# A change to a kernel

A Trainium2 kernel in raw Bass. Each change is traced through the code before it is run; then its result is given, and at the end why.

## The inputs

From the reference program:

~~~python
D_MODEL = 1024
BATCH = 1
SEQ = 256
DEPTH = 2
CHUNK = 64
N_BRANCH = 4
W_BRANCH = 512
LRU_HEADS = 8
LRU_BLOCK = W_BRANCH // LRU_HEADS
LRU_CONV = 4
LRU_C = 8.0
SWA_HEADS = 8
SWA_KV_HEADS = 2
SWA_HEAD_DIM = W_BRANCH // SWA_HEADS
SWA_WINDOW = 128
SWA_PREV_CHUNKS = SWA_WINDOW // CHUNK - 1
ROPE_THETA = 10000.0
MLSTM_HEADS = 4
MLSTM_HEAD_DIM = W_BRANCH // MLSTM_HEADS
CONV_WIDTH = 31
D_FF = 2816
FFN_RESIDUAL = 0.5
PLE_DIM = 256
N_NORMS = 4
LN_EPS = 1e-5
DEEPNORM_ALPHA = (2 * DEPTH) ** 0.25
DEEPNORM_BETA = (8 * DEPTH) ** -0.25
MASK_VALUE = -1e30
_COLS = (W_BRANCH, W_BRANCH,
         SWA_HEADS * SWA_HEAD_DIM, SWA_KV_HEADS * SWA_HEAD_DIM, SWA_KV_HEADS * SWA_HEAD_DIM,
         W_BRANCH, W_BRANCH, W_BRANCH, W_BRANCH, MLSTM_HEADS, MLSTM_HEADS,
         W_BRANCH, W_BRANCH,
         N_BRANCH * D_MODEL)
SPLIT_POINTS = tuple(int(c) for c in np.cumsum(_COLS)[:-1])
N_IN = int(sum(_COLS))
MLSTM_F_COL = SPLIT_POINTS[9]
~~~

## The kernel

This version passes the check below. Parts that the changes do not touch are left out, as marked.

~~~python
from contextlib import ExitStack
import numpy as np
import concourse.bass as bass
from concourse import mybir
F32 = mybir.dt.float32
F32R = mybir.dt.float32r
ALU = mybir.AluOpType
ACT = mybir.ActivationFunctionType
AX_X = mybir.AxisListType.X
P = 128
DEPTH = 2
T = 256
TT = T // P
# ... lines 14 to 17 left out
W = 512
KW = W // P
NB = 4
L = 64
NCH = T // L
# ... lines 23 to 26 left out
ALPHA = float((2 * DEPTH) ** 0.25)
# ... lines 28 to 49 left out
AT_PW = AT_FFN2 + FFN_CHUNKS
AT_PG = AT_PW + 1
CHUNKS = AT_PG + 4
# ... lines 53 to 62 left out
K_ID, K_TRI, K_COS, K_SIN, K_SEL, K_ONE = 0, 128, 256, 512, 768, 896
K_N = K_ONE + 256
# ... lines 65 to 74 left out
def constants():
# ... lines 76 to 83 left out
    for h in range(HEADS_C):
        c[32 * h + h, K_SEL:K_SEL + P] = 1.0
    c[:, K_ONE:] = 1.0
    return c
def build(nc, x, p, ln_g, ln_b, ffn_w_in, ffn_w_out, w_in, b_in, conv_w, conv_b, w_rg, b_rg,
# ... lines 89 to 91 left out
    with ctx:
        def sb(name, shape, dt=F32):
            return ctx.enter_context(nc.sbuf_tensor(name, shape, dt))
        def sem(name):
            return ctx.enter_context(nc.semaphore(name))
        raw = sb("raw", [P, RAWS, SLOT])
        whi = sb("whi", [P, RING, SLOT], F32R)
        wlo = sb("wlo", [P, RING, SLOT], F32R)
        xtok = sb("xtok", [P, TT, D])
        big = sb("big", [P, 2176])
        r = big[:, 0:TT * D].rearrange("p (t d) -> p t d", t=TT)
        gv = sb("gv", [P, D + 8])
        g_bc = gv[:, 0:D]
        b_bc = sb("b_bc", [P, D])
        wide = sb("wide", [P, 2080])
        xT = wide[:, 0:KD * T].rearrange("p (k t) -> p k t", k=KD)
        xhl = sb("xhl", [P, 2, KD, T], F32R)
        xhi, xlo = xhl[:, 0], xhl[:, 1]
        bh = sb("bh", [P, 2 * KW * T], F32R)
        bhi = bh[:, 0:2 * KW * T].rearrange("p (s m t) -> p s m t", s=2, m=KW)
        blo = sb("blo", [P, 2, KW, T], F32R)
        hhi = [bhi[:, 1, 0:2, :], bhi[:, 1, 2:4, :], bhi[:, 0, 2:4, :]]
        hlo = [blo[:, 1, 0:2, :], blo[:, 1, 2:4, :], blo[:, 0, 2:4, :]]
        S = sb("S", [P, 8, 1024])
        kc = sb("kc", [P, K_N])
        pc = sb("pc", [P, DEPTH, PCN])
        w_gates = sb("w_gates", [P, KW, P])
        u_other = sb("u_other", [P, KW, T])
# ... lines 120 to 125 stand in the diff
        sk = sb("sk", [P, 16])
        ifc = sb("ifc", [P, 16])
        row_sets = sb("row_sets", [P, 3, T])
        rows, ifr, ceilings = row_sets[0:4], row_sets[0:16, 0, :], row_sets[:, 1, :]
        rstd = sb("rstd", [P, TT])
        stats = sb("stats", [P, TT, 2, 6])
        mv = sb("mv", [P, TT, 2])
        lam4 = sb("lam4", [P, DEPTH, KW])
        spt = sb("spt", [P, 6, 2 * KW])
        acol = sb("acol", [P, 4, 4])
        emm = sb("emm", [P, 2, 4])
        den = sb("den", [P, 3, 8])
        soft = sb("soft", [P, 5, 16])
        half = sb("half", [P, 1])
        ones_d = sb("ones_d", [P, P])
        gl = big[:, 0:KW * (T + TAPS - 1)].rearrange("p (m t) -> p m t", m=KW)
        yc = big[:, 1144:1144 + 1024].rearrange("p (m t) -> p m t", m=KW)
        axp = wide[:, 0:KW * (T + LTAPS - 1)].rearrange("p (m t) -> p m t", m=KW)
# ... lines 144 to 149 stand in the diff
        E1 = b_bc[:, 0:512].rearrange("p (h t) -> p h t", h=4)
        scT = S[:, 4:6, :].rearrange("p a b -> p (a b)")[:, 0:1536].rearrange("p (h t) -> p h t", h=4)
        qraw = S[:, 6:8, :].rearrange("p a b -> p (a b)")[:, 0:1280].rearrange("p (m t) -> p m t", m=5)
        qrot = S[:, 4:6, :].rearrange("p a b -> p (a b)")[:, 0:1280].rearrange("p (m t) -> p m t", m=5)
        qr = S[:, 2, :].rearrange("p (g c h q) -> p g c h q", g=2, c=NCH, h=2)
        kr = S[:, 3, 0:PAD + T]
# ... lines 156 to 162 stand in the diff
        usum = S[:, 1, 512:1024].rearrange("p (q t) -> p q t", q=2)
        hf = S[:, 1, 0:512].rearrange("p (q t) -> p q t", q=2)
        ps = ctx.enter_context(nc.psum_tensor("ps", [P, 8, 512], F32))
        ident = kc[:, K_ID:K_ID + P]
        def heads_read(a, u):
            return a.rearrange("p (k u m d) -> p u k m d", u=2, m=4, d=64)[:, u]
        def heads_paired(a, u):
            return a.rearrange("p (k m u d) -> p u k m d", u=2, m=4, d=64)[:, u]
        raw_full = [sem(f"raw_full{i}") for i in range(RAWS)]
        a_made = sem("a_made")
        down_done = sem("down_done")
        mix_done = sem("mix_done")
        ifc_made = sem("ifc_made")
        if_T = sem("if_T")
        act_step = sem("act_step")
        ax_made = sem("ax_made")
        bA_made = sem("bA_made")
        bC_made = sem("bC_made")
        bD_made = sem("bD_made")
        bhi_made = sem("bhi_made")
        bk_made = sem("bk_made")
        blo_made = sem("blo_made")
        bq_made = sem("bq_made")
        chunk_used = sem("chunk_used")
        ck_made = sem("ck_made")
        co_made = sem("co_made")
        consts_in = sem("consts_in")
# ... lines 190 to 240 left out
        pb_in = sem("pb_in")
        pg_done = sem("pg_done")
# ... lines 243 to 257 left out
        rows_in = [sem(f"rows_in{l}") for l in range(DEPTH)]
        rows_made = sem("rows_made")
        rstd_made = sem("rstd_made")
        s_done = sem("s_done")
        sc_made = sem("sc_made")
        sgd_made = sem("sgd_made")
        sig_made = sem("sig_made")
        silu_made = sem("silu_made")
        u_made = sem("u_made")
        var_made = sem("var_made")
        vec_step = sem("vec_step")
        vw_made = sem("vw_made")
        whi_made = sem("whi_made")
        wlo_made = sem("wlo_made")
        whi_half = sem("whi_half")
        wif_cast = sem("wif_cast")
        wif_made = sem("wif_made")
        h0_T = sem("h0_T")
        gsum_made = sem("gsum_made")
        x_in = [sem(f"x_in{t}") for t in range(TT)]
        head_in = [sem(f"head_in{i}") for i in range(4)]
        head_hi = sem("head_hi")
        head_lo = sem("head_lo")
        ones_made = sem("ones_made")
        xhat_T = sem("xhat_T")
# ... lines 283 to 288 stand in the diff
        plo = blo[:, 0, 0:2, :]
        block = ctx.enter_context(nc.Block())
        @block.sync
        def _(sp):
            def chunk(c, src, shape, by_rows=False):
                slot = c % RAWS
                if c < 2:
                    dst = raw[:, slot, :].rearrange("p (k u n) -> p k u n", k=4, u=2)
                    for h in range(2):
                        for u in range(2):
                            sp.dma_start(dst[:, 2 * h:2 * h + 2, u], src[:, 2 * h:2 * h + 2, u]).then_inc(head_in[2 * c + h], 16)
                    return
                if c >= RAWS:
                    sp.wait_ge(wlo_made, c - RAWS + 1)
                n = int(np.prod(shape))
                dst = raw[:, slot, 0:n]
                if len(shape) == 2:
                    dst = dst.rearrange("p (k n) -> p k n", k=shape[0])
                elif len(shape) == 3:
                    dst = dst.rearrange("p (k u n) -> p k u n", k=shape[0], u=shape[1])
                for u in range(2):
                    if by_rows:
                        sp.dma_start(dst[64 * u:64 * u + 64], src[u]).then_inc(raw_full[slot], 16)
                        continue
                    a = (slice(None), slice(None), u) if len(shape) == 3 else \
                        (slice(None), slice(u * shape[0] // 2, (u + 1) * shape[0] // 2))
# ... lines 315 to 329 left out
            sp.dma_start(kc[:, K_ID:K_ID + P], consts[:, K_ID:K_ID + P]).then_inc(ident_in, 16)
            sp.dma_start(xtok[:, 0, :], x[0, 0:P, :]).then_inc(x_in[0], 16)
            for l in range(DEPTH):
                base = l * CHUNKS
                ffn(base + AT_FFN1, l, 0)
                for g, off in enumerate(GROUPS):
# ... lines 336 to 339 left out
                    for kk in range(2):
                        chunk(c + kk, tiles(w_in[l], 4 * kk, 4, off, W), (4, W))
                for s in range(8):
                    n, hf_ = ORDER[s // 2], s % 2
                    for kk in range(2):
                        chunk(base + gate_chunk(s, kk), tiles(w_in[l], 4 * kk, 4, GATES + n * D + hf_ * W, W), (4, W))
                    if s == 6:
                        continue
                    for e in (6, 7) if s == 7 else (s,):
                        n, hf_ = ORDER[e // 2], e % 2
                        c = base + branch_chunk(e)
                        if n == 1:
                            heads = w_br[l, n].rearrange("(u m p) n -> u p m n", u=2, p=64)
                            chunk(c, [heads[u, :, :, hf_ * W:hf_ * W + W] for u in range(2)], (4, W), by_rows=True)
                        else:
                            chunk(c, tiles(w_br[l, n], 0, 4, hf_ * W, W), (4, W))
                c = base + AT_OUT
                for kk in range(2):
                    for cg in range(2):
                        chunk(c, tiles(w_out[l], 4 * kk, 4, cg * W, W), (4, W))
# ... lines 360 to 362 left out
                c = base + AT_PG
                for cg in range(2):
                    for kk in range(2):
                        chunk(c, tiles(ple_gate_w[l], 4 * kk, 4, cg * W, W), (4, W))
                        c += 1
            sp.wait_ge(xtok_made, 16 * DEPTH - 2)
            sp.dma_start(out[0, 0:P, :], xtok[:, 0, :]).then_inc(out_done, 16)
            for h in range(2):
                sp.wait_ge(xtok_made, 16 * DEPTH - 1 + h)
                sp.dma_start(out[0, P:T, W * h:W * h + W], xtok[:, 1, W * h:W * h + W]).then_inc(out_done, 16)
            sp.wait_ge(out_done, 48)
        @block.gpsimd
        def _(pool):
# ... lines 376 to 383 left out
            def load_layer(l):
# ... lines 385 to 392 left out
                pool.dma_start(cvb[:, :], b_in[l:l + 1, C_V:C_V + W].to_broadcast([P, W])).then_inc(lay_in, 16)
                pool.dma_start(snk[:, :], sinks[l:l + 1, :].to_broadcast([P, 8])).then_inc(lay_in, 16)
            nc.gpsimd.memset(ones_d[:, :], 1.0 / W).then_inc(ones_made, 1)
            nc.gpsimd.memset(half[:, :], -0.5)
            pool.wait_ge(wlo_made, 10)
            for l in range(DEPTH):
# ... lines 399 to 417 left out
            pool.dma_start(kc[:, K_ID + P:], consts[:, K_ID + P:]).then_inc(consts_in, 16)
            load_gb(0, 0)
            load_layer(0)
            for l in range(DEPTH):
                for i in range(4):
                    nn = 4 * l + i
                    for t in range(TT):
# ... lines 425 to 428 left out
                    if i == 1:
                        pool.dma_start(S[:, 3, 0:512].rearrange("p (t d) -> p t d", t=TT),
                                       p[l, 0].rearrange("(t p) d -> p t d", p=P)).then_inc(p_in, 16)
                        pool.dma_start(S[:, 4, :], ple_gate_b[l:l + 1, :].to_broadcast([P, D])).then_inc(pb_in, 16)
                    if nn < 4 * DEPTH - 1:
                        pool.wait_ge(xtok_made, 4 * (nn + 1))
                        if i == 0:
                            pool.wait_ge(u_made, l + 1)
                            for a in (0, 64):
                                pool.dma_start(u_other[a:a + 64, :, :], s4(1)[64 - a:128 - a, :, :]).then_inc(other_in, 16)
# ... lines 439 to 447 left out
                    if i == 1:
                        if l + 1 < DEPTH:
                            load_layer(l + 1)
        @block.scalar
        def _(act):
# ... lines 453 to 458 left out
            def hi(c, paired=False):
                slot, source = c % RING, c % RAWS
                act.wait_ge(raw_full[source], 32 * ((c + 1) // RAWS))
                if c >= RING:
                    act.wait_ge(chunk_used, c - RING + 1)
                if paired:
                    for u in range(2):
                        nc.scalar.copy(heads_paired(whi[:, slot, :], u), heads_read(raw[:, source, :], u)).then_inc(whi_half, 1)
                else:
                    for u in range(2):
                        half_ = slice(SLOT // 2 * u, SLOT // 2 * (u + 1))
                        nc.scalar.copy(whi[:, slot, half_], raw[:, source, half_]).then_inc(whi_half, 1)
            def his(upto):
                while made[0] < min(upto, DEPTH * CHUNKS):
                    hi(made[0], paired=made[0] % CHUNKS in AT_BQ)
                    made[0] += 1
            def ffn(c0, n0, middle=None):
                for j in range(NFF):
# ... lines 477 to 486 left out
                    if j == 0:
                        act.wait_ge(chunk_used, g + 2)
# ... lines 489 to 492 left out
                    if j == 0:
# ... lines 494 to 497 left out
                        nc.scalar.copy(hhi[0], ps[:, 7, :].rearrange("p (q t) -> p q t", q=2)).then_inc(hhi_made, 1)
                        his(g + RING + 2)
                    else:
                        act.wait_ge(h_made, 2 * n + 2)
                        nc.scalar.copy(hhi[j % HIDS], hf).then_inc(hhi_made, 1)
                        his(g + RING + 2)
            def split_x(n, t):
                for g in range(2):
                    act.wait_ge(xhat_T, 4 * n + 2 * t + g + 1)
                    half_x = ps[:, 2 + 2 * t + g, :].rearrange("p (k t) -> p k t", k=4)
                    nc.scalar.copy(xhi[:, 4 * g:4 * g + 4, P * t:P * t + P], half_x).then_inc(xhi_made, 1)
            def evac(l, dst, func, col, bank, signal, tiles=KW):
                for m in range(tiles):
                    ins = nc.scalar.activation(dst[:, m, :], ps[:, bank + m // 2, 256 * (m % 2):256 * (m % 2) + 256],
                                               func, bias=pc[:, l, col + m:col + m + 1])
                ins.then_inc(signal, 1)
            def flat(bank, n):
                return ps[:, bank:bank + n, :].rearrange("p a b -> p (a b)")
            def head(i):
                act.wait_ge(head_in[i], 32)
                nc.scalar.copy(whi[:, i // 2, 1024 * (i % 2):1024 * (i % 2) + 1024],
# ... lines 519 to 525 left out
            for l in range(DEPTH):
# ... lines 527 to 529 left out
                nc.scalar.copy(wifs[:, :, 0:8], wif[:, :, :]).then_inc(wif_cast, 1)
# ... lines 531 to 534 left out
                if l == 0:
                    act.wait_ge(pc_made, DEPTH)
# ... lines 537 to 539 left out
                def group(g):
                    his(base + AT_IN + 2 * g + RING + 1)
                    act.wait_ge(chunk_used, base + AT_IN + 2 * g + 2)
# ... lines 543 to 545 left out
                nc.scalar.copy(ifr[:, :], ps[0:16, 6, 0:256]).then_inc(ifr_made, 1)
                group(1)
                evac(l, sg, ACT.Sigmoid, bias_col(D_G), 2, sgd_made)
# ... lines 549 to 558 left out
                for h in range(1, 4):
                    nc.scalar.copy(ceilings[32 * h:32 * h + 4, :], ceilings[0:4, :]).then_inc(rows_spread, 1)
# ... lines 561 to 563 left out
                evac(l, s4(3), ACT.Sigmoid, PC_RG, 4, gates_made)
                evac(l, s4(4), ACT.Sigmoid, PC_RG + 4, 6, gates_made)
# ... lines 566 to 581 left out
                nc.scalar.copy(bhi[:, 0, :, :], s4(5)).then_inc(bhi_made, 1)
                group(7)
                evac(l, s4(3), ACT.Sigmoid, bias_col(C_O), 2, co_made)
# ... lines 585 to 587 left out
                act.wait_ge(chunk_used, base + AT_STEP)
# ... lines 589 to 593 left out
                for s in range(8):
                    n = ORDER[s // 2]
                    if s == 4:
                        act.wait_ge(pv_done, l + 1)
                        nc.scalar.copy(bhi[:, 0, :, :].rearrange("p m t -> p (m t)"), flat(4, 2)).then_inc(bhi_made, 1)
# ... lines 599 to 603 left out
                    if s == 6:
# ... lines 605 to 615 left out
                        nc.scalar.copy(bhi[:, 1, :, :], s4(1)).then_inc(bhi_made, 1)
                    act.wait_ge(chunk_used, base + gate_chunk(s, 1) + 1)
# ... lines 618 to 620 left out
                    elif s < 7:
                        act.wait_ge(prod_made, 8 * l + s)
                    if s < 7:
                        evac(l, sg, ACT.Sigmoid, bias_col(GATES + n * D + (s % 2) * W), 0, sig_made)
                    else:
                        evac(l, s4(4), ACT.Sigmoid, bias_col(GATES + n * D + (s % 2) * W), 4, sig_made)
                    if s == 0:
                        act.wait_ge(bC_made, l + 1)
                        nc.scalar.copy(bhi[:, 1, :, :], s4(3)).then_inc(bhi_made, 1)
                    if s == 3:
                        act.wait_ge(p_T, l + 1)
                        for pr in range(2):
                            ins = nc.scalar.copy(S[:, 4 + pr, :], flat(4 + 2 * pr, 2))
                        ins.then_inc(pt_made, 1)
                for h in range(2):
                    act.wait_ge(prod_made, 8 * l + 7 + h)
                    nc.scalar.copy(xhi[:, 4 * h:4 * h + 4, :], merged[:, 4 * h:4 * h + 4, :]).then_inc(mhi_made, 1)
                    his(base + AT_OUT + 3 + h)
                his(base + AT_FFN2 + 2)
                split_x(4 * l + 2, 0)
                his(base + AT_FFN2 + 4)
                split_x(4 * l + 2, 1)
# ... lines 643 to 648 stand in the diff
                his(base + CHUNKS)
                split_x(4 * l + 3, 1)
                for a, (t, c) in enumerate(BY_TOKENS):
                    if a == 2:
# ... lines 653 to 661 stand in the diff
        @block.vector
        def _(dve):
            made = [0]
            step = [0]
            def link(ins):
                step[0] += 1
                ins.then_inc(vec_step, 1)
                dve.wait_ge(vec_step, step[0])
            def lo(c, paired=False):
                slot, source = c % RING, c % RAWS
                for u in range(2):
                    dve.wait_ge(whi_half, 2 * (c - 2) + u + 1)
                    if paired:
                        low, source_, high = [f(a, u) for f, a in ((heads_paired, wlo[:, slot, :]), (heads_read, raw[:, source, :]),
                                                                   (heads_paired, whi[:, slot, :]))]
                    else:
                        half_ = slice(SLOT // 2 * u, SLOT // 2 * (u + 1))
                        low, source_, high = wlo[:, slot, half_], raw[:, source, half_], whi[:, slot, half_]
                    ins = nc.vector.tensor_tensor(low, source_, high.bitcast(F32), ALU.subtract)
                ins.then_inc(wlo_made, 1)
            def los(upto):
                while made[0] < min(upto, DEPTH * CHUNKS):
                    lo(made[0], paired=made[0] % CHUNKS in AT_BQ)
                    made[0] += 1
            def ffn(c0, n0, middle=None):
# ... lines 687 to 692 left out
                def sums(n, q, g):
                    if q == 0:
                        dve.wait_ge(gate0_done, n + 1)
                    else:
                        dve.wait_ge(chunk_used, g + 2)
# ... lines 698 to 706 left out
                for j in range(NFF):
# ... lines 708 to 722 left out
                    nc.vector.tensor_tensor(hlo[j % HIDS], src, hhi[j % HIDS].bitcast(F32),
                                            ALU.subtract).then_inc(hlo_made, 1)
                    los(g + RING + 2)
            def low_x(n, t):
                for g in range(2):
                    dve.wait_ge(xhi_made, 4 * n + 2 * t + g + 1)
                    cols = slice(P * t, P * t + P)
                    nc.vector.tensor_tensor(xlo[:, 4 * g:4 * g + 4, cols],
                                            ps[:, 2 + 2 * t + g, :].rearrange("p (k t) -> p k t", k=4),
                                            xhi[:, 4 * g:4 * g + 4, cols].bitcast(F32), ALU.subtract).then_inc(xlo_made, 1)
            def half_of(a, t, c):
                return a[:, t, W * c:W * c + W]
            def norm(l, i, quarters, following, middle=None):
                nn = 4 * l + i
                last = nn == 4 * DEPTH - 1
                if nn == 0:
                    for t in range(TT):
# ... lines 740 to 742 left out
                def normalise(t):
                    dve.wait_ge(gb_in, 32 * (nn + 1))
                    dve.wait_ge(var_made, 2 * nn + t + 1)
                    for c in range(2):
                        ins = nc.vector.scalar_tensor_tensor(half_of(r, t, c), half_of(r, t, c), mv[:, t, 0:1],
                                                             g_bc[:, W * c:W * c + W], ALU.subtract, ALU.mult)
                        link(ins)
                    dve.wait_ge(rstd_made, 2 * nn + t + 1)
                    for c in range(2):
                        nc.vector.scalar_tensor_tensor(half_of(xtok, t, c), half_of(r, t, c), rstd[:, t:t + 1],
                                                       b_bc[:, W * c:W * c + W], ALU.mult,
                                                       ALU.add).then_inc(xtok_made, 1)
                for a, (t, c, make) in enumerate(quarters):
                    make()
                    ins = nc.vector.bn_stats(stats[:, t, c, :], half_of(r, t, c))
                    if c == 1:
# ... lines 759 to 761 left out
                        if last or (i == 3 and t == 0):
# ... lines 763 to 769 left out
            def ffn_quarters(n, last_chunk):
                def make(a, t, c):
                    if a < 3:
                        dve.wait_ge(down_done, 3 * n + a + 1)
                    else:
                        dve.wait_ge(chunk_used, last_chunk + 1)
# ... lines 776 to 802 left out
            def channel_sum(a, signal):
                pairs = big[:, 0:512].rearrange("p (m t) -> p m t", m=2)
                link(nc.vector.tensor_tensor(pairs, a[:, 0:2, :], a[:, 2:4, :], ALU.add))
                nc.vector.tensor_tensor(csum, pairs[:, 0, :], pairs[:, 1, :], ALU.add).then_inc(signal, 1)
            def branch_low(slot, src, count):
                dve.wait_ge(bhi_made, count)
                nc.vector.tensor_tensor(blo[:, slot, :, :], src, bhi[:, slot, :, :].bitcast(F32),
                                        ALU.subtract).then_inc(blo_made, 1)
            def merged_low(l, h):
                dve.wait_ge(mhi_made, 2 * l + h + 1)
                nc.vector.tensor_tensor(xlo[:, 4 * h:4 * h + 4, :], merged[:, 4 * h:4 * h + 4, :],
                                        xhi[:, 4 * h:4 * h + 4, :].bitcast(F32),
                                        ALU.subtract).then_inc(mlo_made, 1)
            def parameters():
                for l in range(DEPTH):
# ... lines 818 to 821 left out
            def decay_arguments():
                dve.wait_ge(pc_made, DEPTH)
                for l in range(DEPTH):
# ... lines 825 to 828 left out
                    if l + 1 < DEPTH:
# ... lines 830 to 839 left out
            def head_low(i):
# ... lines 841 to 844 left out
                part = slice(1024 * (i % 2), 1024 * (i % 2) + 1024)
                nc.vector.tensor_tensor(wlo[:, i // 2, part], raw[:, i // 2, part], whi[:, i // 2, part].bitcast(F32),
                                        ALU.subtract).then_inc(wlo_made if i % 2 else head_lo, 1)
# ... lines 848 to 853 left out
            for l in range(DEPTH):
# ... lines 855 to 859 left out
                nc.vector.tensor_tensor(wifs[:, :, 8:16], wif[:, :, :], wifs[:, :, 0:8].bitcast(F32),
                                        ALU.subtract).then_inc(wif_made, 1)
# ... lines 862 to 864 left out
                def group(g):
                    los(base + AT_IN + 2 * g + RING + 1)
                    dve.wait_ge(chunk_used, base + AT_IN + 2 * g + 2)
                group(0)
                for t in range(TT):
# ... lines 870 to 883 left out
                ifc2 = ifc[:, :].rearrange("p (t x) -> p t x", t=TT)
                fcol = ifc2[:, :, 4:8]
                f8 = [fg[:, k, :].rearrange("p (t h) -> p t h", t=TT) for k in (0, 4)]
                both = ps[:, 6, 256:288].rearrange("p (t h x) -> p t h x", t=TT, h=2)
                link(nc.vector.tensor_tensor(ifc2, both[:, :, 0], bif[:, :].unsqueeze(1).to_broadcast([P, TT, 8]), ALU.add))
# ... lines 889 to 906 left out
                link(nc.vector.tensor_tensor_scan(cum, kc[0:4, K_ONE:K_ONE + T], ps[0:4, 7, 256:512], 0.0, ALU.mult, ALU.add))
                link(nc.vector.tensor_tensor(rows[:, 0, :], ps[0:4, 7, 0:256], cum, ALU.subtract))
# ... lines 909 to 935 left out
                for h in range(4):
                    mt = ps[:, 4 + h, 256:512]
                    nc.vector.tensor_scalar(E0[:, h, :], mt, acol[:, 0, h:h + 1], 0.0, ALU.subtract, ALU.max)
                    ins = nc.vector.tensor_scalar(E1[:, h, :], mt[:, P:T], acol[:, 1, h:h + 1], 0.0,
                                                  ALU.subtract, ALU.max)
# ... lines 941 to 960 left out
                tri = kc[:, K_TRI:K_TRI + P].unsqueeze(1).to_broadcast([P, 4, P])
# ... lines 962 to 981 left out
                for s in range(8):
                    if s == 1:
                        branch_low(1, s4(3), NB * l + 2)
                        dve.wait_ge(v_turned, l + 1)
                        nc.vector.tensor_copy(vw[:, :, :].rearrange("p c e -> p (c e)"), ps[:, 7, :]).then_inc(vw_made, 1)
                        dve.wait_ge(rot_in, 64 * (l + 1))
                        cos = kc[:, K_COS:K_COS + T].unsqueeze(1)
                        sin = kc[:, K_SIN:K_SIN + T].unsqueeze(1)
# ... lines 990 to 993 left out
                        for g in range(2):
                            a, b = (q[:, 2 * g:2 * g + 2, :].rearrange("p h (c q) -> p c h q", c=NCH) for q in (qraw, qrot))
# ... lines 996 to 999 left out
                    if s == 6:
                        dve.wait_ge(mean_done, l + 1)
                        nc.vector.tensor_tensor(yc, yc, ps[:, 6, 0:256].unsqueeze(1).to_broadcast([P, KW, T]),
                                                ALU.subtract).then_inc(d_made, 1)
# ... lines 1004 to 1027 left out
                    if s == 1:
# ... lines 1029 to 1033 left out
                        for hp in range(2):
                            for u in range(2):
                                a = slice(64 * hp, 64 * hp + 64)
# ... lines 1037 to 1044 left out
                        nc.vector.tensor_tensor(soft[:, 2, :], sk[:, :], soft[:, 1, :], ALU.subtract)
                        nc.vector.tensor_tensor(pf, sf, soft[:, 1, :].unsqueeze(2).to_broadcast([P, 16, P]),
                                                ALU.subtract).then_inc(p_arg, 1)
# ... lines 1048 to 1057 left out
                    for e in (6, 7) if s == 7 else (s,):
                        dve.wait_ge(chunk_used, base + branch_chunk(e) + 1)
# ... lines 1060 to 1063 left out
                        gate = S[:, 4, :] if e == 7 else S[:, 0, :]
                        if e < 2:
                            nc.vector.tensor_tensor(half_m, br, gate, ALU.mult).then_inc(prod_made, 1)
                        else:
                            dve.wait_ge(prod_made, 8 * l + e)
                            link(nc.vector.tensor_tensor(S[:, 3, :], br, gate, ALU.mult))
                            nc.vector.tensor_tensor(half_m, half_m, S[:, 3, :], ALU.add).then_inc(prod_made, 1)
                        if e == 6:
                            merged_low(l, 0)
                            los(base + AT_OUT + 2)
                        if e == 4:
                            conv_taps(l, 8)
                los(base + AT_OUT + 3)
                merged_low(l, 1)
                los(base + AT_FFN2 + 1)
                def mixed(a, t, c):
                    if t == 0:
                        dve.wait_ge(mix_done, 2 * l + c + 1)
                    else:
                        dve.wait_ge(chunk_used, base + AT_FFN2 - 1 + c)
                    residual(t, c, ps[:, 4 + 2 * t + c, :])
                norm(l, 1, [(t, c, lambda a=a, t=t, c=c: mixed(a, t, c)) for a, (t, c) in enumerate(BY_TOKENS)],
                     base + AT_FFN2)
                def embed():
                    pT = S[:, 3, 512:1024]
                    dve.wait_ge(p_turned, l + 1)
                    nc.vector.tensor_copy(pT, ps[:, 6, :]).then_inc(pT_made, 1)
# ... lines 1091 to 1096 stand in the diff
                dve.wait_ge(pb_in, 16 * (l + 1))
                def gate(a):
                    t, c = BY_TOKENS[a]
                    if t == 0:
                        dve.wait_ge(pg_done, 2 * l + c + 1)
                    else:
                        dve.wait_ge(chunk_used, base + AT_PG + 2 * c + 2)
                    nc.vector.tensor_tensor(S[:, 5 + t, W * c:W * c + W], ps[:, 2 + 2 * t + c, :],
                                            S[:, 4, W * c:W * c + W], ALU.add).then_inc(z_made, 1)
# ... lines 1106 to 1112 stand in the diff
                        low_x(4 * l + 4, 0)
                    e = S[:, 5 + t, W * c:W * c + W]
                    dve.wait_ge(zs_made, 4 * l + a + 1)
                    link(nc.vector.tensor_tensor(e, e, ps[:, 6 * t + c, :], ALU.mult))
                    residual(t, c, e)
                norm(l, 3, [(t, c, lambda a=a, t=t, c=c: embedded(a, t, c)) for a, (t, c) in enumerate(BY_TOKENS)],
                     base + CHUNKS)
        @block.tensor
        def _(pe):
            xh, xl = xhi, xlo
            def mm3(dst, a_hi, a_lo, b_hi, b_lo, start, stop):
                nc.tensor.matmul(dst, a_hi, b_hi, start=start, stop=False, skip_group_check=True)
                nc.tensor.matmul(dst, a_hi, b_lo, start=False, stop=False, skip_group_check=True)
                return nc.tensor.matmul(dst, a_lo, b_hi, start=False, stop=stop, skip_group_check=True)
            def weights(c, k, n):
                slot = c % RING
                return [w[:, slot, 0:k * n].rearrange("p (k n) -> p k n", k=k) for w in (whi, wlo)]
            def chunk_ready(c, j=0):
                pe.wait_ge(wlo_made, c + 1 + RING * j)
            def fresh_tokens(c0, t, bank, n, signal=None, between=None):
                for kk in range(2):
                    chunk_ready(c0 + kk)
                    pe.wait_ge(xhi_made, 4 * n + 2 * t + kk + 1)
                    by_whi, by_wlo, by_xlo = token_products(c0, t, bank, kk)
# ... lines 1137 to 1142 left out
                    for k in range(4):
                        ins = by_xlo(k, last=kk == 1 and k == 3)
                    if t == 1:
                        ins.then_inc(chunk_used, 1)
                if signal is not None:
                    ins.then_inc(signal, 1)
            def token_products(c0, t, bank, kk):
                x = slice(P * t, P * t + P)
                w, v = weights(c0 + kk, 4, W)
                def one(a, b, k, first=False, last=False):
                    return nc.tensor.matmul(ps[:, bank, :], a[:, 4 * kk + k, x], b[:, k, :], start=first, stop=last,
                                            skip_group_check=True)
                return (lambda k: one(xh, w, k, first=kk == 0 and k == 0), lambda k, last=False: one(xh, v, k, last=last),
                        lambda k, last=False: one(xl, w, k, last=last))
            def first_tokens(signal, between):
                for kk in range(2):
# ... lines 1159 to 1174 left out
                        pe.wait_ge(xlo_made, 2)
                        by_xlo(0)
                        by_xlo(1)
                        pe.wait_ge(head_lo, 2)
                        by_wlo(0)
                        by_wlo(1)
                        pe.wait_ge(whi_made, 2)
                        by_whi(2)
                        by_whi(3)
                        by_xlo(2)
                        by_xlo(3)
                        between()
                    chunk_ready(kk)
                    by_wlo(2)
                    ins = by_wlo(3, last=kk == 1)
                ins.then_inc(signal, 1)
            def cm_chunk(c, kk, bank, bh, bl, first=True, last=True):
                chunk_ready(c)
                w, v = weights(c, 4, W)
                for m in range(KW):
                    for k in range(4):
                        ins = mm3(ps[:, bank + m // 2, 256 * (m % 2):256 * (m % 2) + 256],
# ... lines 1197 to 1209 stand in the diff
                    ins.then_inc(signal, 1)
            def turn_half(n, t, g):
                if n > 0:
                    pe.wait_ge(xtok_made, 4 * (n - 1) + 2 * t + 1 + g)
                for k in range(4):
                    ins = nc.tensor.transpose(ps[:, 2 + 2 * t + g, P * k:P * k + P],
                                              xtok[:, t, 512 * g + P * k:512 * g + P * k + P], ident)
                ins.then_inc(xhat_T, 1)
            def turn_x(n, t):
                for g in range(2):
                    turn_half(n, t, g)
            def ffn(c0, n0, version, middle=None, late=None):
                def turn_hidden():
                    pe.wait_ge(h_made, 2 * n0 + 2)
                    for q in range(2):
                        for t in range(TT):
                            ins = nc.tensor.transpose(ps[:, 7, 256 * q + P * t:256 * q + P * t + P],
                                                      hf[:, t, P * q:P * q + P], ident)
                    ins.then_inc(h0_T, 1)
                def gate_up(j):
                    n, c = n0 + j, c0 + gu_at(j)
                    for kk in range(2):
                        chunk_ready(c + kk)
                        w, v = [a[:, (c + kk) % RING, :].rearrange("p (k u n) -> p k u n", k=4, u=2) for a in (whi, wlo)]
                        for q in (1, 0) if j == 1 and kk == 0 else (0, 1):
# ... lines 1235 to 1238 left out
                            for u in range(2):
                                for k in range(4):
                                    nc.tensor.matmul(ps[:, 2 * q + u, :], w[:, k, u, P * q:P * q + P], xhl[:, :, 4 * kk + k, :],
                                                     start=kk == 0 and k == 0, stop=False, skip_group_check=True)
                                    ins = nc.tensor.matmul(ps[:, 2 * q + u, 256:512], v[:, k, u, P * q:P * q + P],
                                                           xh[:, 4 * kk + k, :], start=False, stop=kk == 1 and k == 3,
                                                           skip_group_check=True)
                            if kk == 1 and q == 0:
                                ins.then_inc(gate0_done, 1)
                        ins.then_inc(chunk_used, 1)
                        if j == 1 and kk == 0:
                            turn_hidden()
                def down(j, t):
# ... lines 1252 to 1256 left out
                    for cg in range(2):
                        for k in range(2):
                            ins = mm3(ps[:, 4 + 2 * t + cg, :], hi[:, k, P * t:P * t + P], lo[:, k, P * t:P * t + P],
                                      w[:, k, W * cg:W * cg + W], v[:, k, W * cg:W * cg + W],
                                      start=j == 0 and k == 0, stop=j == NFF - 1 and k == 1)
                        if t == 1 and cg == 1:
                            ins.then_inc(chunk_used, 1)
# ... lines 1264 to 1274 left out
                else:
                    fresh_tokens(c0, 0, 0, version, signal=gate0_done, between=first_half if early else None)
# ... lines 1277 to 1285 left out
                for t in range(TT):
                    down(0, t)
                for j in range(2, NFF - 2):
                    gate_up(j)
                    for t in range(TT):
# ... lines 1291 to 1300 left out
                if late is not None:
                    pe.wait_ge(pc_made, DEPTH)
                turn_x(version + 1, 0)
                down(NFF - 1, 1)
            def parameters():
                for l in range(DEPTH):
# ... lines 1307 to 1313 left out
            def keep_busy(count):
                for _ in range(count):
                    nc.tensor.matmul(ps[:, 7, 0:P], ones_d[:, :], ones_d[:, :], start=True, stop=True, skip_group_check=True)
# ... lines 1317 to 1322 left out
            for l in range(DEPTH):
# ... lines 1324 to 1328 left out
                def group(g, between=None):
                    off = GROUPS[g]
                    bank = 2 * (g % 2)
                    if out_by[g] is not None:
                        pe.wait_ge(*out_by[g])
                    if off == "kv":
# ... lines 1335 to 1337 left out
                        for m in range(2):
                            for k in range(KD):
                                ins = mm3(ps[:, bank, 256 * m:256 * m + 256], w[:, k, P * m:P * m + P],
                                          v[:, k, P * m:P * m + P], xh[:, k, :], xl[:, k, :],
                                          start=m == 0 and k == 0, stop=k == KD - 1)
                        ins.then_inc(chunk_used, 1)
                        return
                    for kk in range(2):
                        if kk == 1 and between is not None:
                            between()
                        cm_chunk(base + AT_IN + 2 * g + kk, kk, bank, xh, xl, first=kk == 0, last=kk == 1)
                def mm(dst, a, b, start=True, stop=True):
                    return nc.tensor.matmul(dst, a, b, start=start, stop=stop, skip_group_check=True)
# ... lines 1351 to 1355 left out
                for k in range(KD):
                    mm(ps[0:16, 6, 0:256], wifs[:, k, :], xh[:, k, :], start=k == 0, stop=False)
                    ins = mm(ps[0:16, 6, 0:256], wifs[:, k, :], xl[:, k, :], start=False, stop=k == KD - 1)
# ... lines 1359 to 1361 left out
                for t in range(TT):
# ... lines 1363 to 1367 left out
                for g in range(2):
                    for t in range(TT):
# ... lines 1370 to 1374 left out
                def gate_blocks():
                    pe.wait_ge(u_made, l + 1)
                    pe.wait_ge(other_in, 32 * (l + 1))
                    for m in range(KW):
                        cols = slice(256 * (m % 2), 256 * (m % 2) + 256)
                        for g, inputs in enumerate((s4(1), u_other)):
# ... lines 1381 to 1386 left out
                pe.wait_ge(consts_in, 16)
# ... lines 1388 to 1390 left out
                for t in range(TT):
# ... lines 1392 to 1394 left out
                for h in range(4):
                    if h == 3:
                        pe.wait_ge(cols_T, l + 1)
                    ins = mm(ps[:, 4 + h, 256:512], kc[32 * h:32 * h + 4, K_SEL:K_SEL + P], ceilings[32 * h:32 * h + 4, :])
# ... lines 1399 to 1410 left out
                for t in range(TT):
# ... lines 1412 to 1418 left out
                def product(s, bank):
                    pe.wait_ge(blo_made, NB * l + s // 2 + 1)
                    slot = STEP_SLOT[s // 2]
                    cm_chunk(base + branch_chunk(s), 0, bank, bhi[:, slot, :, :], blo[:, slot, :, :])
                for s in range(8):
# ... lines 1424 to 1427 left out
                    for kk in range(2):
# ... lines 1429 to 1431 left out
                        cm_chunk(base + gate_chunk(s, kk), kk, 4 if s == 7 else 0, xh, xl, first=kk == 0, last=kk == 1)
                    if s == 0:
                        pe.wait_ge(hc_made, l + 1)
                        for h in range(4):
                            for t in range(TT):
# ... lines 1437 to 1440 left out
                    if s == 1:
# ... lines 1442 to 1444 left out
                        for ch in range(NCH):
# ... lines 1446 to 1474 left out
                    if s == 0:
                        for ch in range(NCH):
                            ins = nc.tensor.transpose(ps[:, 7, P * ch:P * ch + P], vT[:, L * ch:L * ch + P], ident)
                        ins.then_inc(v_turned, 1)
                    if s == 3:
                        pe.wait_ge(pt_made, l + 1)
                        for ch in range(NCH):
                            for kv in range(2):
                                for par in range(2):
                                    dst = ps[64 * par:64 * par + 64, 4 + kv, :].rearrange("p (a t) -> p a t", a=2)
                                    ins = mm(dst[:, :, L * ch:L * ch + L], vw[:, ch, 64 * par:64 * par + 64],
# ... lines 1486 to 1488 left out
                def out(kk, cg, t):
                    tokens(base + AT_OUT + 2 * kk + cg, kk, 4, cg, t, mix_done if kk == 1 and t == 0 else None, last=t == 1)
# ... lines 1491 to 1500 left out
                out(1, 1, 1)
                def embedding_input():
                    pe.wait_ge(p_in, 16 * (l + 1))
                    for k in range(2):
                        for t in range(TT):
                            ins = nc.tensor.transpose(ps[:, 6, 256 * k + P * t:256 * k + P * t + P],
                                                      S[:, 3, 256 * t + P * k:256 * t + P * k + P], ident)
                    ins.then_inc(p_turned, 1)
                ffn(base + AT_FFN2, (2 * l + 1) * NFF, nn + 2, middle=embedding_input)
                def embedding(t):
                    w, v = weights(base + AT_PW, 2, D)
                    for cg in range(2):
                        for k in range(2):
                            ins = mm3(ps[:, 6 * t + cg, :], phi[:, k, P * t:P * t + P], plo[:, k, P * t:P * t + P],
                                      w[:, k, W * cg:W * cg + W], v[:, k, W * cg:W * cg + W], start=k == 0, stop=k == 1)
                    return ins
                chunk_ready(base + AT_PW)
                pe.wait_ge(plo_made, l + 1)
                pe.wait_ge(h_made, 2 * (2 * l + 2) * NFF)
                embedding(0)
                pe.wait_ge(var_made, 2 * (nn + 3))
                embedding(1).then_inc(chunk_used, 1)
# ... lines 1523 to 1529 stand in the diff
                gate(1, 0, 0)
                gate(1, 1, 0)
                gate(0, 0, 1)
                gate(0, 1, 1)
                gate(1, 0, 1)
                if l + 1 < DEPTH:
                    turn_x(nn + 4, 0)
                gate(1, 1, 1)
_INS = ["x", "p", "ln_g", "ln_b", "ffn_w_in", "ffn_w_out", "w_in", "b_in", "conv_w", "conv_b", "w_rg",
        "b_rg", "lru_lambda", "sinks", "dw_w", "dw_b", "cln_g", "cln_b", "w_br", "w_out", "ple_w",
        "ple_gate_w", "ple_gate_b"]
def kernel(**inputs):
    import concourse.bacc as bacc
    from concourse.bass_utils import run_bass_kernel_spmd
    nc = bacc.Bacc("TRN2", target_bir_lowering=False, num_devices=1)
    arrays = {f"in_{n}": np.ascontiguousarray(inputs[n]) for n in _INS}
    arrays["in_consts"] = constants()
    args = [nc.dram_tensor(n, a.shape, mybir.dt.from_np(a.dtype), kind="ExternalInput").ap()
            for n, a in arrays.items()]
    out = nc.dram_tensor("out_x", (1, T, D), F32, kind="ExternalOutput").ap()
    build(nc, *args, out)
    got = run_bass_kernel_spmd(nc, [arrays], core_ids=[0])
    return got.results[0]["out_x"]
~~~

## The check

Each version is built for the chip and then run in the instruction-level simulator with its race detector on. The run must end, and the outputs must be finite and agree with the reference within bounds. A version can fail by a data race, a semaphore race, a deadlock, NaN or inf, wrong values, a read of memory that it has not written, or a refusal by the build. The simulator fills memory that was never written with NaN and refuses most reads of bytes that still belong to an earlier tile.

## Change 1, to the kernel above

~~~diff
--- before.py
+++ after.py
@@ -120,6 +120,7 @@
         wif = sb("wif", [P, KD, 8])
         wifs = sb("wifs", [P, KD, 16], F32R)
         bif = sb("bif", [P, 8])
+        bias_pair = sb("bias_pair", [P, W], F32R)
         fg = sb("fg", [P, 5, 8])
         cvb = sb("cvb", [P, W])
         snk = sb("snk", [P, 8])
@@ -144,6 +145,11 @@
         vext = gv[:, :].rearrange("p (s h e) -> p s h e", s=2, h=4)
         merged = xT
         csum = big[:, 512:768]
+        one_row = wifs.rearrange("p k n -> p (k n)")
+        def summed_by_pe(l, a):
+            return a == TT * 2 - 1 or (a > 0 and l + 1 < DEPTH)
+        def z_count(l, a):
+            return l + (0 if a == 0 else 1) if l + 1 < DEPTH else l + min(a + 1, 3)
         def s4(i):
             return S[:, i, :].rearrange("p (m t) -> p m t", m=KW)
         E0 = S[:, 1, :].rearrange("p (h t) -> p h t", h=4)
@@ -156,7 +162,7 @@
         vT = S[:, 7, 512:512 + PAD + T]
         Pm = S[:, 6:8, :].rearrange("p a (h j) -> p a h j", h=8)
         PT = S[:, 4:6, :].rearrange("p a (h j) -> p a h j", h=8)
-        vw = sb("vw", [P, NCH, P])
+        vw = u_other[:, 0:2, :].rearrange("p m (c e) -> p (m c) e", c=2)
         sg = s4(0)
         sil = S[:, 0, 0:512].rearrange("p (q t) -> p q t", q=2)
         gsum = S[:, 0, 512:1024].rearrange("p (q t) -> p q t", q=2)
@@ -283,6 +289,8 @@
         xhi_made = sem("xhi_made")
         xlo_made = sem("xlo_made")
         xtok_made = sem("xtok_made")
+        bias_hi = sem("bias_hi")
+        bias_made = sem("bias_made")
         z_made = sem("z_made")
         zs_made = sem("zs_made")
         phi = bhi[:, 0, 0:2, :]
@@ -643,6 +651,11 @@
                 def embed():
                     act.wait_ge(pT_made, l + 1)
                     nc.scalar.copy(phi, S[:, 3, 512:1024].rearrange("p (k t) -> p k t", k=2)).then_inc(phi_made, 1)
+                    act.wait_ge(pb_in, 16 * (l + 1))
+                    for c in range(2):
+                        nc.scalar.copy(bias_pair[64 * c:64 * c + 64], S[64 * c:64 * c + 64, 4, W * c:W * c + W]).then_inc(bias_hi, 1)
+                    act.wait_ge(consts_in, 16)
+                    nc.scalar.copy(one_row, kc[:, K_SEL:K_SEL + P]).then_inc(bias_made, 1)
                 ffn(base + AT_FFN2, (2 * l + 1) * NFF, embed)
                 his(base + AT_PW + 2)
                 split_x(4 * l + 3, 0)
@@ -653,9 +666,16 @@
                         his(base + CHUNKS + 2)
                     if a == 3 and l + 1 < DEPTH:
                         split_x(4 * l + 4, 0)
-                    act.wait_ge(z_made, 4 * l + a + 1)
                     z = S[:, 5 + t, W * c:W * c + W]
-                    nc.scalar.activation(z, z, ACT.Sigmoid).then_inc(zs_made, 1)
+                    if summed_by_pe(l, a):
+                        if t == 0:
+                            act.wait_ge(pg_done, 2 * l + c + 1)
+                        else:
+                            act.wait_ge(chunk_used, base + AT_PG + 2 * c + 2)
+                        nc.scalar.activation(z, ps[:, 2 + 2 * t + c, :], ACT.Sigmoid).then_inc(zs_made, 1)
+                    else:
+                        act.wait_ge(z_made, z_count(l, a))
+                        nc.scalar.activation(z, z, ACT.Sigmoid).then_inc(zs_made, 1)
                 if l + 1 < DEPTH:
                     his(base + CHUNKS + 4)
                     split_x(4 * l + 4, 1)
@@ -1091,6 +1111,11 @@
                     dve.wait_ge(phi_made, l + 1)
                     nc.vector.tensor_tensor(plo, pT.rearrange("p (k t) -> p k t", k=2), phi.bitcast(F32),
                                             ALU.subtract).then_inc(plo_made, 1)
+                    dve.wait_ge(bias_hi, 2 * l + 2)
+                    for c in range(2):
+                        rows_ = slice(64 * c + 32, 64 * c + 64)
+                        nc.vector.tensor_tensor(bias_pair[rows_], S[rows_, 4, W * c:W * c + W], bias_pair[rows_].bitcast(F32),
+                                                ALU.subtract).then_inc(bias_made, 1)
                 ffn(base + AT_FFN2, (2 * l + 1) * NFF, embed)
                 norm(l, 2, ffn_quarters(2 * l + 1, base + AT_PW - 1), base + AT_PW)
                 los(base + CHUNKS)
@@ -1106,7 +1131,8 @@
                 def embedded(a, t, c):
                     if a == 2:
                         los(base + CHUNKS + 1)
-                    gate(a)
+                    if not summed_by_pe(l, a):
+                        gate(a)
                     if l + 1 < DEPTH and a == 2:
                         los(base + CHUNKS + 2)
                     if l + 1 < DEPTH and a == 3:
@@ -1197,13 +1223,13 @@
                                   w[:, k, P * m:P * m + P], v[:, k, P * m:P * m + P], bh[:, 4 * kk + k, :], bl[:, 4 * kk + k, :],
                                   start=first and k == 0 and m % 2 == 0, stop=last and k == 3)
                 ins.then_inc(chunk_used, 1)
-            def tokens(c, kk, bank, cg, t, signal=None, last=False):
+            def tokens(c, kk, bank, cg, t, signal=None, last=False, begun=False):
                 chunk_ready(c)
                 w, v = weights(c, 4, W)
                 for k in range(4):
                     ins = mm3(ps[:, bank + 2 * t + cg, :], xh[:, 4 * kk + k, P * t:P * t + P],
                               xl[:, 4 * kk + k, P * t:P * t + P], w[:, k, :], v[:, k, :],
-                              start=kk == 0 and k == 0, stop=kk == 1 and k == 3)
+                              start=kk == 0 and k == 0 and not begun, stop=kk == 1 and k == 3)
                 if last:
                     ins.then_inc(chunk_used, 1)
                 elif signal is not None:
@@ -1523,7 +1549,13 @@
                 def gate(cg, kk, t):
                     if cg == 0:
                         pe.wait_ge(xlo_made, 4 * (nn + 3) + 2 * t + kk + 1)
-                    tokens(base + AT_PG + 2 * cg + kk, kk, 2, cg, t, pg_done if kk == 1 and t == 0 else None, last=t == 1)
+                    by_pe = summed_by_pe(l, 2 * t + cg)
+                    if kk == 0 and by_pe:
+                        pe.wait_ge(bias_made, 3 * l + 3)
+                        nc.tensor.matmul(ps[:, 2 + 2 * t + cg, :], one_row[64 * cg:64 * cg + 64], bias_pair[64 * cg:64 * cg + 64],
+                                         start=True, stop=False, skip_group_check=True)
+                    tokens(base + AT_PG + 2 * cg + kk, kk, 2, cg, t, pg_done if kk == 1 and t == 0 else None, last=t == 1,
+                           begun=by_pe)
                 gate(0, 0, 0)
                 turn_x(nn + 3, 1)
                 gate(0, 1, 0)
~~~

### Trace

1. The diff in order.
 - Hunk 1: new SBUF tensor `bias_pair` [128, 512] F32R.
 - Hunk 2: `one_row`, a view of `wifs`; helpers `summed_by_pe` and `z_count`.
 - Hunk 3: `vw` stops being its own tensor and becomes a view of `u_other[:, 0:2, :]`.
 - Hunk 4: semaphores `bias_hi`, `bias_made`.
 - Hunk 5: ScalarE `embed` copies the gate bias into `bias_pair` and the selector columns into `one_row`.
 - Hunk 6: the ScalarE sigmoid reads either PSUM banks 3 to 5, or `z` in `S[:, 5 + t]` after a wait on `z_made` at `z_count(l, a)`.
 - Hunk 7: VectorE subtracts on partitions 32 to 63 and 96 to 127 of `bias_pair`.
 - Hunk 8: VectorE `gate(a)` runs only when `summed_by_pe` is false.
 - Hunks 9 and 10: `tokens` gains `begun`, and a K=64 bias matmul opens the group.

2. Space. `bias_pair` adds 512 * 4 = 2048 bytes per partition; the old `vw` took 4 * 128 * 4 = 2048 bytes. Growth is zero.

3. Does the `vw` view have the right shape? `u_other[:, 0:2, :]` is [128, 2, 256]; splitting 256 into c=2 and e=128 gives [128, 4, 128], and NCH is 4. The view is contiguous, so `vw[:, :, :].rearrange("p c e -> p (c e)")` matches the 512 columns of bank 7.

4. Does `vw` trample live bytes of `u_other`? The PE reads `u_other` in `gate_blocks`, after `pe.wait_ge(other_in, 32 * (l + 1))`. VectorE writes `vw` at s == 1 after `dve.wait_ge(v_turned, l + 1)`, whose increment sits on a later transpose. The Trainium skill's TensorE page states that matmuls complete in program order, so the reads are finished. The next layer's DMA into `u_other` follows `pool.wait_ge(xtok_made, 4 * (nn + 1))` with nn = 4, a count of 20, beyond all of layer 0. Any other reader of `u_other` would sit in left-out lines; none is printed.

5. Is the bias sum numerically right? The constants put ones in rows 32h + h: 0, 33, 66 and 99. For cg = 0, rows 0 to 63 hold ones at 0 and 33; row 0 of `bias_pair` holds the high part, row 33 the low part. For cg = 1, rows 66 and 99 play the same roles, with bias columns 512 to 1023. Every partition of `S[:, 4, :]` carries the broadcast bias, and all rows are written by the ScalarE copies. The result is high plus low in all 128 output rows.

6. Operands of the new matmul: stationary [64, 128] at partition 0 or 64, moving [64, 512], output one bank of 512 fp32. That is within one bank and on legal row starts. `start=True` on it and `not begun` on the first product leave exactly one clearing matmul in the group. The subtraction keeps its SBUF operands on one quadrant, 32 or 96. `wifs.rearrange` is applied to the handle instead of a slice; the shape 8 * 16 = 128 works, and the tensor form of rearrange is a documented one.

7. Can `bias_made` be met by the wrong increments? Per layer there are one from ScalarE and two from VectorE; PE waits for 3l + 3, the full total. Layer 1's contributions cannot precede the layer 0 wait, since they depend on later PE work. VectorE waits `bias_hi` at 2l + 2, again the full total from one engine. Closed.

8. `wifs` reuse. The layer 0 writes to `one_row` follow PE's use of `wifs` in `ps[0:16, 6, 0:256]`, because ScalarE has since waited on many later PE results such as `chunk_used`. In layer 1, `nc.scalar.copy(wifs[:, :, 0:8], ...)` follows the a = 3 wait `act.wait_ge(chunk_used, base + AT_PG + 2 * c + 2)`, here base + AT_PG + 4, which covers all bias matmuls. VectorE's write of columns 8 to 15 reads the columns just cast, so it sits behind that copy; its exact wait is left out.

9. Which quarters use PE? With DEPTH = 2: l = 0 gives false, true, true, true; l = 1 gives false, false, false, true. VectorE therefore increments `z_made` once in layer 0 (a = 0), reaching 1, then three times in layer 1, reaching 2, 3 and 4.

10. Do the `z_count` values match? For l = 1: a = 0 gives 1 + 1 = 2, a = 1 gives 3, a = 2 gives 4. All match. For l = 0, a = 0 the expression is `l + (0 if a == 0 else 1)` = 0, while the required count is 1. The other arm of that branch, a > 0, is never used because those quarters are summed by PE. So the only use in layer 0 is `act.wait_ge(z_made, 0)`, met at once.

11. Is the a = 0 sigmoid ordered by something else? Before the loop ScalarE runs `his(base + CHUNKS)` and `split_x(4 * l + 3, 1)`. The latter waits for `xhat_T` from `turn_x(nn + 3, 1)`, which PE issues between `gate(0, 0, 0)` and `gate(0, 1, 0)`. That transpose depends on `xtok_made` from norm 2, earlier in VectorE's program than `gate(0)`. VectorE's write of `S[:, 5, 0:512]` first needs `pg_done` at 1, which comes only after `gate(0, 1, 0)`. `his` waits on `chunk_used` and `raw_full`, and no printed PE or DMA step depends on `z_made`. No printed chain runs from the VectorE write to the ScalarE read.

12. The consequence. ScalarE does `nc.scalar.activation(z, z, ACT.Sigmoid)` on `S[:, 5, 0:512]`, while VectorE writes those bytes in `nc.vector.tensor_tensor(S[:, 5 + t, ...], ps[:, 2, :], ..., ALU.add).then_inc(z_made, 1)`. Both a read and a write conflict with VectorE's write. Nor does VectorE wait for ScalarE before its write: `zs_made` at 1 is awaited only after `gate(a)`. If ScalarE runs first, the sigmoid acts on old contents and the raw gate sum replaces it, so values would also be wrong. The old contents come from earlier uses of `S[:, 5]`, so unwritten memory is not the first issue.

13. Remaining places. For a > 0 in layer 0, ScalarE reads bank 3 after `pg_done` at 2 and banks 4 and 5 after `chunk_used`; each is a finished group. The later `turn_x(nn + 4, 0)` into banks 2 and 3 waits for `xtok_made`, which follows `zs_made` for both quarters. `pb_in` is loaded at i == 1 before the second FFN and waits on none of the new semaphores, so no cycle appears.

14. Weighing. The shape, space, accumulation and reuse checks close. One fault stands: the zero wait for layer 0, quarter 0, which leaves two engines on the same SBUF bytes with no order on any schedule. Wrong values are a consequence that comes after the race. The forecast is a data race on `S[:, 5, 0:512]`.

Verdict before the run: it fails with a data race (chance of passing: 3 in 100).

### Result

The version failed with a data race.

~~~text
RaceCondition: Single-core race (core 0)
WRITE(S) without proper synchronization with prior op WRITE(S) which is Activation instruction #428, but this WRITE is only synchronized with Activation instructions through #427.
Prior Instruction I-1732 : ACT Activation wait:S[z_made]>=0 out=[dt.float32@S_set+5120:[[8192, 128], [1, 512]]] in=[dt.float32@S_set+5120:[[8192, 128], [1, 512]], 0, 1, 0] func=ActivationFunctionType.Sigmoid  update:S[zs_made]++1
Current Instruction I-4002 : DVE TensorTensor wait:S[pg_done]>=1 out=[dt.float32@S_set+5120:[[8192, 128], [1, 512]]] in=[dt.float32@ps_set+1024:[[4096, 128], [1, 512]], dt.float32@S_set+4096:[[8192, 128], [1, 512]]] op=AluOpType.add  update:S[z_made]++1
~~~

## Trying a fix

Step 10 already found it; `wait:S[z_made]>=0` on ACT I-1732 is its zero count. DVE I-4002, `update:S[z_made]++1`, writes the same `S` range from 5120, namely `S[:, 5, 0:512]`. `z_count(0, 0)` must be 1; layer 1's counts already fit.

~~~diff
--- before.py
+++ after.py
@@ -150,5 +150,5 @@
             return a == TT * 2 - 1 or (a > 0 and l + 1 < DEPTH)
         def z_count(l, a):
-            return l + (0 if a == 0 else 1) if l + 1 < DEPTH else l + min(a + 1, 3)
+            return l + min(a + 1, 3)
         def s4(i):
             return S[:, i, :].rearrange("p (m t) -> p m t", m=KW)
~~~

The waits that use `z_count` become 1 in layer 0 and 2, 3, 4 in layer 1, each matching one VectorE increment, so every in-place sigmoid follows its sum. `gate(0)` needs `pg_done` at 1 and nothing from that sigmoid, so no cycle forms. No space is added. The remaining risk is a fault hidden behind the first one, in the reuse of `u_other` or `wifs`; the printed waits order both, which favours a pass. Chance of passing: 88 in 100.

The patched version passed the check.

The run confirms that the counts 1 in layer 0 and 2, 3, 4 in layer 1 close the race and that the check meets no second fault; the patched version was not run on a chip. The patch cures the fault with exact counts and gives up nothing. The wait `act.wait_ge(z_made, z_count(l, a))` is another place to mend. "the printed waits order both" goes too far: VectorE's wait before its `wifs` subtraction is left out.

## Why change 1 failed

The deciding rule: a wait for at least a count orders a read behind a write only if that count cannot be reached without the write's own increment or one ordered after the write. The Trainium skill's overview agrees that engines are ordered only by semaphores. Before the change, `act.wait_ge(z_made, 4 * l + a + 1)` gave 1 here. A chip would be harmed: it has the same zero wait, so the sigmoid could read old bytes and the raw sum could remain in `z` (not run).

The trace in hindsight. Steps 10 to 12 decided it, and they hold: the count, the missing order and the bytes are those of the message. The patched version keeps the `vw` view, `one_row`, `bias_pair` and the opening bias matmul, so the check accepts what steps 3 to 8 closed. Step 4 left open other readers of `u_other`, step 8 the exact wait before VectorE's `wifs` subtraction, and steps 5 and 13 take the values of `HEADS_C` and `BY_TOKENS` from left-out lines. The trace named no second fault, and the run showed none.

To carry over. When a change skips some of a semaphore's increments and puts a formula in place of the wait count, tabulate the increments and the formula for each layer and quarter, the first included; a wait for 0 orders nothing.
